# A change to a kernel

A Trainium2 kernel in Tile. Each change is traced through the code before it is run; then its result is given, and at the end why.

## The inputs

From the reference program:

~~~python
D_MODEL = 1024
BATCH = 1
SEQ = 256
DEPTH = 1
HEAD_DIM = 64
N_HEADS_MOBA = 8
N_HEADS_SB = 8
MOBA_WIDTH = N_HEADS_MOBA * HEAD_DIM
SB_WIDTH = N_HEADS_SB * HEAD_DIM
N_BRANCHES = 2
IN_WIDTH = 3 * MOBA_WIDTH + 3 * SB_WIDTH + N_BRANCHES * D_MODEL
MOBA_BLOCK = 256
MOBA_TOPK = 3
MOBA_Q_CHUNK = 16
SB_Q_BLOCK = 128
D_FF = 2816
CONV_WIDTH = 3
REL_BUCKETS = 32
REL_MAX_DIST = 128
NORM_EPS = 1e-6
NEG_INF = -1e30
DEPTH_2 = 2
GRID_W = 64
CTX_LEN = 256
EPS = 1e-6
A_WIDTH = D_MODEL // 2
A_CONV_W = 31
B_GROUPS = 4
B_WIDTH = D_MODEL // 2
B_GROUP_DIM = B_WIDTH // B_GROUPS
C_WIDTH = D_MODEL // 2
C_CONV_W = 3
N_Q_HEADS = (D_MODEL // 2) // HEAD_DIM
N_KV_HEADS = max(N_Q_HEADS // 4, 1)
Q_GROUP = N_Q_HEADS // N_KV_HEADS
ATT_WIDTH = N_Q_HEADS * HEAD_DIM
KV_WIDTH = N_KV_HEADS * HEAD_DIM
WINDOW = 128
BLOCK = 128
ROPE_BASE = 10000.0
NEG_INF_2 = -1e30
EVEN_IN = 3 * A_WIDTH + 2 * B_WIDTH
EVEN_MIX = A_WIDTH + B_WIDTH
ODD_MIX = C_WIDTH + ATT_WIDTH
def setup_inputs(seed=0):
    out = dict(first_inputs(seed))
    for name, value in second_inputs(seed + 1).items():
        if name != "x":
            out[name + "_2"] = value
    return out
def setup_inputs(seed=0):
    import zlib
    import numpy as np
    out = dict(_drawn_inputs(seed))
    spreads = {}
    factors = {'b_conv': 4.628,
     'ctx_2': 16.248,
     'c_ctx_2': 7.575,
     'e_norm_2': 8.0,
     'e_b_mod_2': 5.238,
     'e_a_conv_b_2': 8.0,
     'e_a_ln_g_2': 8.0,
     'e_a_ln_b_2': 8.0,
     'e_a_pw_b_2': 8.0,
     'o_norm_2': 7.673,
     'o_b_mod_2': 3.637,
     'o_sink_2': 8.0,
     'final_norm_2': 8.43}
    for name, (base, spread) in spreads.items():
        noise = np.random.default_rng([zlib.crc32(name.encode()), seed]).standard_normal(out[name].shape)
        drawn = base * np.exp(spread * noise) if base else spread * noise
        out[name] = __import__('jax').numpy.asarray(drawn.astype(out[name].dtype))
    for name, factor in factors.items():
        out[name] = (out[name] * factor).astype(out[name].dtype)
    return out
~~~

## The kernel

This version passes the check below. Parts that the changes do not touch are left out, as marked.

~~~python
import math
from contextlib import ExitStack, nullcontext
import numpy as np
import concourse.bass as bass
import concourse.tile as tile
from concourse import mybir
from concourse._compat import with_exitstack
F = mybir.dt.float32
R = mybir.dt.float32r
AF = mybir.ActivationFunctionType
ALU = mybir.AluOpType
PSUM = bass.MemoryType.PSUM
DRAM = bass.MemoryType.DRAM
T = 256
D = 1024
DFF = 2816
KW = {"schedule_with_timeline_sim": True}
NEG = -1e30
EPS = 1e-6
BIG = 13
FQ, FN = 2, (1, 0, 2, 2)
# ... lines 22 to 27 stand in the diff
EL = 132
CG = 1
F1 = 6
F2 = 8
OQ, ON = 3, (2, 0, 1, 2)
RLD, REL, HK = 0, 2, 3
def _bucket(n):
    n_f = np.maximum(n, 16).astype(np.float32)
    large = 16 + (np.log(n_f / np.float32(16)) / np.float32(math.log(8.0)) * np.float32(16)).astype(np.int32)
    return np.where(n < 16, n, np.minimum(large, 31))
def shape_constants():
    f = np.float32
    p = np.arange(128)
    eye = np.eye(128, dtype=f)
    tri = (p[:, None] >= p[None, :]).astype(f)
    ones = np.ones((128, 128), f)
    swap = np.zeros((128, 128), f)
    swap[p, p ^ 16] = 1.0
    stick = np.where(p[:, None] < p[None, :], 0.0, NEG).astype(f)
    z = np.zeros((128, 128), f)
    sel = np.zeros((128, 12), f)
    for j in range(8):
        sel[j::32, j] = 1.0
# ... lines 51 to 54 left out
    k_0 = np.concatenate([eye, sel, ones], axis=1).astype(f)
    k_a = np.concatenate([tri, stick, z, stick], axis=1).astype(f)
# ... lines 57 to 74 left out
    m1 = np.where(p[None, :] >= p[:, None], 0.0, NEG).astype(f)
    m0 = np.where(p[None, :] <= p[:, None], 0.0, NEG).astype(f)
    k_f = np.concatenate([m1, z, z, z, m0, z, z], axis=1).astype(f)
# ... lines 78 to 90 left out
def whole(ctx: ExitStack, tc: tile.TileContext, I, out):
    nc = tc.nc
    V, S, PE, G, Q = nc.vector, nc.scalar, nc.tensor, nc.gpsimd, nc.sync
    cp = ctx.enter_context(tc.tile_pool(name="cp", bufs=1))
    wp = ctx.enter_context(tc.tile_pool(name="wp", bufs=4))
    bp = ctx.enter_context(tc.tile_pool(name="bp", bufs=BIG))
    xp = ctx.enter_context(tc.tile_pool(name="xp", bufs=4))
    tp = ctx.enter_context(tc.tile_pool(name="tp", bufs=6))
    up = ctx.enter_context(tc.tile_pool(name="up", bufs=2))
    sp = ctx.enter_context(tc.tile_pool(name="sp", bufs=8))
    mm = ctx.enter_context(tc.tile_pool(name="mm", bufs=3, space=PSUM))
    at = ctx.enter_context(tc.tile_pool(name="at", bufs=4, space=PSUM))
# ... lines 103 to 105 left out
    def nm(s):
        uid[0] += 1
        return f"{s}_{uid[0]}"
    def big(shape, dt=F, s="b"):
        return bp.tile(shape, dt, tag="b4", name=nm(s))
    def tmp(shape, dt=F, s="t"):
        return tp.tile(shape, dt, tag="t2", name=nm(s))
    def tmp3(shape, s="t3", dt=F):
        return tp.tile(shape, dt, tag="t3", name=nm(s), bufs=4)
    def tmpw(shape, s):
        return tp.tile(shape, F, tag="ws", name=nm(s), bufs=3)
# ... lines 117 to 119 left out
    def bank(s="ps"):
        if wide[0]:
            wide[1] += 1
            if wide[1] % 2:
                return abank(s)
        return mm.tile([128, 512], F, tag="mm", name=nm(s))
    def abank(s="pa"):
        return at.tile([128, 512], F, tag="at", name=nm(s))
    def two(ap):
        return ap.rearrange("p (a b) -> p a b", a=2)
# ... lines 130 to 145 left out
    def vtrans(key, tl, n):
        ps = abank()
# ... lines 148 to 155 left out
    eye, sel, ones = k0[:, 0:128], k0[:, 128:140], k0[:, 140:268]
# ... lines 157 to 159 left out
    def tokens(src, s):
        t = [big([128, D], s=s) for _ in range(2)]
# ... lines 162 to 167 left out
        raw = wp.tile([128, 2048], F, tag="raw", name=nm("raw"), bufs=5)
# ... lines 169 to 171 left out
    def split(v, k, c, after=None):
        h = wp.tile([128, k, c], R, tag="wh", name=nm("wh"))
        l = wp.tile([128, k, c], R, tag="wl", name=nm("wl"))
        S.copy(h, v)
        with tc.issue_after(after) if after else nullcontext():
            last[0] = V.tensor_tensor(l, v, h.bitcast(F), op=ALU.subtract).ins
        return h, l
    def split_to(src, hv, lv):
        S.copy(hv, src)
        V.tensor_tensor(lv, src, hv.bitcast(F), op=ALU.subtract)
    def parts(k, s, new=big):
        nt = -(-k // 4)
        return Parts([new([128, 4, 256], R, s + "h") for _ in range(nt)],
                     [new([128, 4, 256], R, s + "l") for _ in range(nt)], 4)
    def stream(s):
        return parts(8, s, lambda shape, dt, s: xp.tile(shape, dt, tag="x", name=nm(s)))
# ... lines 188 to 193 left out
    def silu_cols(cols_ap, n, dsts):
        th = small(n, "th")
        S.activation(th, cols_ap, AF.Tanh, scale=0.5)
        V.scalar_tensor_tensor(th, th, 1.0, cols_ap, op0=ALU.add, op1=ALU.mult)
        for i, d in enumerate(dsts):
            V.tensor_scalar(d, th[:, 8 * i : 8 * i + 8], 0.5, None, op0=ALU.mult)
    ps = abank()
# ... lines 201 to 204 left out
    def flush():
        while pending:
            pending.pop(0)()
    def mod_done(dst, cps, kind, bname, g, i0, n):
# ... lines 209 to 211 left out
        if kind == "sc":
            V.scalar_tensor_tensor(dst, cps, 1.0, bc, op0=ALU.add, op1=ALU.add)
            gc = col(g, i0 % 8, n)
            V.tensor_tensor(dst, dst, gc.rearrange("p (n t) -> p n t", t=2) if n > 1 else gc, op=ALU.mult)
        else:
            V.tensor_tensor(dst, cps, bc, op=ALU.add)
# ... lines 218 to 221 left out
    for w, cz, off, b, kind, g, outs in (
# ... lines 223 to 232 left out
        ts = [cp.tile([128, 8], F, tag=nm("mc"), name=nm("mc")) for _ in outs]
        for i in range(4):
            todo.append((w, cz, off, i, b, kind, g, outs, ts))
    n_todo = len(todo)
    loaded, mod_ps = [], [None]
    def mod_load():
        spec = todo.pop(0)
        o0 = spec[2] + 256 * spec[3]
        loaded.append((spec, load(spec[0][:, o0 : o0 + 256], 8, 256)))
    def mod_mul():
        (w, cz, off, i, b, kind, g, outs, ts), raw = loaded.pop(0)
        if i == 0:
            mod_ps[0] = sm.tile([128, 512], F, tag="sm", name=nm("psm"))
        ps = mod_ps[0]
        for k in range(2):
            for q in range(4):
                PE.matmul(ps[32 * q : 32 * q + 32, 0:256], cz[:, 4 * k + q, 6 - 2 * i : 38 - 2 * i], raw[:, 4 * k + q, :],
                          start=i + k == 0, stop=i + k == 4, tile_position=(0, 32 * q), skip_group_check=True)
# ... lines 251 to 253 left out
        S.copy(ms, ps[:, 0:256])
        def finish():
            pc = abank("pmc")
            for t in range(2):
                PE.matmul(pc[:, 8 * t : 8 * t + 8], ms[:, 128 * t : 128 * t + 128], sel[:, 0:8],
                          start=t == 0, stop=True, skip_group_check=True)
            cps = pc[:, 0:16].rearrange("p (t n s) -> p n t s", t=2, s=2)
            for j, o in enumerate(outs):
                mod_done(ts[j], cps[:, :, :, j], kind, b, g, off // 128, 8)
                cols[o] = ts[j]
        pending.append(finish)
    def fill(n, limit=99):
        for _ in range(n):
            flush()
            if loaded:
                mod_mul()
            if todo and n_todo - len(todo) < limit:
                mod_load()
    def quarter():
        flush()
        mod_mul()
    def need(name):
        flush()
        while name not in cols:
            fill(1)
            flush()
    def transposed(xin, xT):
        for k2 in range(4):
            ps = abank()
            for j in range(2):
                for a in range(2):
                    k = 2 * k2 + j
                    PE.transpose(ps[:, 256 * j + 128 * a : 256 * j + 128 * a + 128],
                                 xin[a][:, 128 * k : 128 * k + 128], eye)
            if k2 % 2:
                S.copy(xT[:, 2 * k2 : 2 * k2 + 2, :], two(ps))
            else:
                V.tensor_copy(xT[:, 2 * k2 : 2 * k2 + 2, :], two(ps))
    def rstd_tokens(xin):
        ss = small(2, "ss")
        for a in range(2):
            junk = big([128, D], s="junk")
            S.activation(junk, xin[a], AF.Square, accum_out=ss[:, a : a + 1])
        V.tensor_scalar(ss, ss, 1.0 / D, EPS, op0=ALU.mult, op1=ALU.add)
# ... lines 298 to 300 left out
    class Sums:
        def __init__(self, n, m=1):
            self.ps = abank()
            self.n, self.m = n, m
            self.i = [0] * m
            self.late = []
            self.part = None
        def later(self, sl, w=0):
            self.late.append((sl, w))
        def catch_up(self):
            for sl, w in self.late:
                self.add(sl, w)
            self.late = []
        def add(self, sl, w=0):
            i = self.i[w]
            g = i % 4
            PE.matmul(self.ps[32 * g : 32 * g + 32, 256 * w : 256 * w + 256], ones[:, 0:32], sl,
                      start=w == 0 and i < 4, stop=i >= self.n - 4, tile_position=(0, 32 * g),
                      skip_group_check=True)
            self.i[w] += 1
        def collect(self):
            self.catch_up()
            w = 256 * self.m
            self.part = part = tmp([128, 512], s="part")
            S.copy(part[:, :w], self.ps[:, :w])
        def result(self, s):
            if not self.part:
                self.collect()
            part = self.part
            ps = abank()
            for t in range(2 * self.m):
                PE.matmul(ps[:, t : t + 1], part[:, 128 * t : 128 * t + 128], sel[:, s : s + 1],
                          start=t == 0, stop=True, skip_group_check=True)
            return ps[:, 0 : 2 * self.m]
    def plain_squares(c, xT, sums):
        sq = tmp([128, 256], s="sq")
        S.activation(sq, xT[:, c], AF.Square)
        sums.later(sq)
    def rstd_of(mean_sq, n=2):
        ve = small(n, "ve")
        V.tensor_scalar(ve, mean_sq, EPS, None, op0=ALU.add)
        r = small(n, "rstd")
        G.tensor_tensor(r, ve, nhalf[:, 0:n], op=ALU.pow)
        return r
    def spread(r):
        ps = abank()
        dg = tmp([128, 2, 128], s="dg")
        V.tensor_tensor(dg, eye[:, None, :].to_broadcast([128, 2, 128]), r[:, :, None].to_broadcast([128, 2, 128]),
                        op=ALU.mult)
        PE.matmul(ps[:, 0:256], ones, dg.rearrange("p a b -> p (a b)"), start=True, stop=True)
        return ps[:, 0:256]
    def modulated(xT, rb, A, B, X, ks=range(8)):
        us = {}
        def low(k):
            newest[0] = V.scalar_tensor_tensor(X.l(k), us[k], B[:, k : k + 1], X.h(k).bitcast(F), op0=ALU.add,
                                               op1=ALU.subtract).ins
        for k in ks:
            u = us[k] = tmp([128, 256], s="um")
            V.scalar_tensor_tensor(u, xT[:, k], A[:, k : k + 1], rb, op0=ALU.mult, op1=ALU.mult)
            S.activation(X.h(k), u, AF.Identity, bias=B[:, k : k + 1])
# ... lines 361 to 363 left out
    def mac_b(dst, h, l, c, X, k, kk, first, last):
        wh, wl = h[:, kk, c : c + 128], l[:, kk, c : c + 128]
        PE.matmul(dst, wh, X.h(k), start=first, stop=False, skip_group_check=True)
        PE.matmul(dst, wh, X.l(k), start=False, stop=False, skip_group_check=True)
        PE.matmul(dst, wl, X.h(k), start=False, stop=last, skip_group_check=True)
    def run(gen, n=9999):
        for _ in range(n):
            if next(gen, 1) == 1:
                return
    def gen_b(src, nk, Xs, evac, hook=None, prime=False, first=0):
        ncol = src.shape[1]
        wid = min(512 if nk == 4 else 256, ncol)
        kc = min(nk, 8)
        ns = len(Xs)
        for c in range(0, ncol, wid):
            raws = [(k0_, min(kc, nk - k0_)) for k0_ in range(0, nk, kc)]
            pss = None
            for k0_, kn in raws:
                rv = load(src[128 * k0_ : 128 * (k0_ + kn), c : c + wid], kn, wid)
                per = min(1024 // kc, wid)
                if pss is None:
                    pss = [bank() for _ in range(wid // 128 * ns // 2)]
                if prime and c == 0:
                    hls = [split(rv[:, :, s0 : s0 + per], kn, per) for s0 in range(0, wid, per)]
                    yield
                    for kk in range(kn):
                        for ct, (h, l) in enumerate(hls):
                            mac_b(pss[0][:, 256 * ct : 256 * ct + 256], h, l, 0, Xs[0], kk, kk,
                                  kk == 0 and ct == 0, kk == nk - 1)
                        if kk < kn - 1:
                            yield
                    evac(1, pss[0])
                    yield
                    continue
                for s0 in range(0, wid, per):
                    h, l = split(rv[:, :, s0 : s0 + per], kn, per)
                    for j in range(per // 128):
                        ct = s0 // 128 + j
                        for n in range(kn):
                            kk = (n + first) % kn
                            k = k0_ + kk
                            for i, X in enumerate(Xs):
                                u = ct * ns + i
                                dst = pss[u // 2][:, 256 * (u % 2) : 256 * (u % 2) + 256]
                                mac_b(dst, h, l, 128 * j, X, k, kk, k0_ + n == 0 and u % 2 == 0, k0_ + n == nk - 1)
                            if n < kn - 1:
                                yield
                        if k0_ + kn == nk and (ns == 2 or ct % 2 == 1):
                            evac(c // 128 + ct, pss[(ct * ns + ns - 1) // 2])
                        yield
                if hook:
                    hook()
    def proj_b(*a, **kw):
        run(gen_b(*a, **kw))
    def gen_a(src, Xs, evac, hook=None):
        pss = [bank() for _ in range(2)] + [abank() for _ in range(2 * len(Xs) - 2)]
        for c in range(2):
            raw = load(src[512 * c : 512 * c + 512, :], 4, 512)
            for s in range(2):
                h, l = split(raw[:, 2 * s : 2 * s + 2, :], 2, 512)
                for kk in range(2):
                    mac_a(pss, Xs, h[:, kk], l[:, kk], 4 * c + 2 * s + kk)
                    yield
            if hook:
                hook()
        for i, p in enumerate(pss):
            evac(i, p)
    def proj_a(*a, **kw):
        run(gen_a(*a, **kw))
    def weave(gen, *acts):
        for n, *fs in acts:
            run(gen, n)
            for f in fs:
                f()
        run(gen)
    def mac_a(pss, Xs, wh, wl, k):
        for i, p in enumerate(pss):
            X, t0 = Xs[i // 2], 128 * (i % 2)
            xh, xl = X.h(k)[:, t0 : t0 + 128], X.l(k)[:, t0 : t0 + 128]
# ... lines 443 to 446 left out
    X = stream("xm")
    A_m = cp.tile([128, 8], F, tag="A_m", name="A_m")
    B_m = cp.tile([128, 8], F, tag="B_m", name="B_m")
    win = I["w_in"][0]
    v0, v1 = tmp([128, 128], s="v0"), tmp([128, 128], s="v1")
    def ada_load(k):
        res = []
        for i in range(2):
# ... lines 455 to 457 left out
            res.append(t)
        return res
    def ada_products(raws, early=False):
        ps = sm.tile([128, 512], F, tag="sm", name=nm("psm"))
        for k in range(4):
            for q in range(4):
                kk = 4 * (q % 2) + k
                PE.matmul(ps[32 * q : 32 * q + 32, 0:128], cz1[:, kk, 6:38], raws[q // 2][:, kk, :],
                          start=k == 0, stop=k == 3, tile_position=(0, 32 * q))
        ms = tmp([128, 128], s="msb")
        (V.tensor_copy if early else S.copy)(ms, ps[:, 0:128])
        return ms
    def ada_use(k, ms):
        ps = abank()
# ... lines 472 to 474 left out
        modulated(xT, rb, A_m, B_m, X, [k])
    def win_load(k):
        return load(win[128 * k : 128 * k + 128, 0:1536], 1, 1536)
    def win_qk(k):
        h, l = hl[k][0]
        dst = [acc_q[ct // 2][:, 256 * (ct % 2) : 256 * (ct % 2) + 256] for ct in range(8)]
        for ct in range(8):
            w = h[:, 0, 128 * ct : 128 * ct + 128]
            PE.matmul(dst[ct], w, X.h(k), start=k == 0 and ct % 2 == 0, stop=False, skip_group_check=True)
            PE.matmul(dst[ct], w, X.l(k), start=False, stop=False, skip_group_check=True)
        for ct in (0, 1, 4, 5, 2, 3, 6, 7):
            PE.matmul(dst[ct], l[:, 0, 128 * ct : 128 * ct + 128], X.h(k), start=False, stop=k == 7,
                      skip_group_check=True)
            if k == 7 and ct % 2 == 1:
                o, i = (qa if ct < 4 else ka_)[:, ct % 4 - 1 : ct % 4 + 1, :], two(acc_q[ct // 2])
                if ct < 4:
                    V.tensor_scalar(reverse(o), blocks(i), 0.125, None, op0=ALU.mult)
                else:
                    (V.tensor_copy if ct == 5 else S.copy)(o, i)
    def win_v(k):
        h, l = hl[k][1]
        mac_a(acc_v, [X], h[:, 0], l[:, 0], k)
# ... lines 497 to 503 left out
    def split_win(k, after=None):
# ... lines 505 to 516 left out
    rbp = spread(rx)
# ... lines 518 to 522 left out
    acc_q = [bank() for _ in range(3)] + [abank()]
    acc_v = [abank() for _ in range(2)]
    with tc.manual_schedule(engines={PE.engine, Q.engine}):
        for i in range(8):
            if i == 7:
                va = big([128, 2, 512], s="va")
                qa = big([128, 4, 256], s="qa")
                ka_ = big([128, 4, 256], s="ka")
# ... lines 531 to 541 left out
            if i == RLD:
                ka = tmpw([128, 512], "kap")
                Q.dma_start(ka, I["k_a"])
                tri, stick = ka[:, 0:128], ka[:, 128:512]
                kb = big([32, 768], s="kb")
                Q.dma_start(kb, I["k_b"])
                rl = tmp([8, 32], s="rl")
                Q.dma_start(rl, I["rel_bias"])
            if i == REL:
                ps = abank()
# ... lines 552 to 554 left out
                ps = abank()
                PE.matmul(ps[:8, :384], rlT, kb[:, 0:384], start=True, stop=True)
                bz = tmp([8, 384], s="bz")
                V.tensor_tensor(bz, ps[:8, :384], kb[:8, 384:768], op=ALU.add)
                dr = dp.tile([8, 384], F, tag="dr", name="dr")
                Q.dma_start(dr, bz)
            if i == HK:
                hk = [big([128, 4, 256], s="hk") for _ in range(2)]
# ... lines 563 to 566 left out
                vtrans(5, v1, n1)
                silu_cols(vT[5][:, 0:16], 16, [cz2[:, :, 6], cz2[:, :, 7]])
    for i in range(2):
        S.copy(va[:, i], acc_v[i])
    cT = cp.tile([128, 8, 256], F, tag="cT", name="cT")
    c_in = tokens(I["ctx_2"], "cin")
    rbc = cp.tile([128, 256], F, tag="rbc", name="rbc")
    def qk_proj(c0, scale, s):
        o = big([128, 4, 256], s=s)
        def ev(ct, ps):
            V.tensor_scalar(o[:, ct - 1 : ct + 1, :], two(ps), scale, None, op0=ALU.mult)
        return o, gen_b(win[:, c0 : c0 + 512], 8, [X], ev)
    def pv_pair(hp, v, pT, X_o, rev=False):
        ps = abank()
        for j in range(2):
            hc = 128 * hp + 64 * j
            PE.matmul(ps[64 * j : 64 * j + 64, 0:256], v[:, 0, hc : hc + 64], pT[:, j, 0:256],
                      start=True, stop=False, tile_position=(0, 64 * j), skip_group_check=True)
        for j in range(2):
            hc = 128 * hp + 64 * j
            PE.matmul(ps[64 * j : 64 * j + 64, 128:256], v[:, 1, hc : hc + 64], pT[:, j, 256:384],
                      start=False, stop=True, tile_position=(0, 64 * j), skip_group_check=True)
# ... lines 589 to 594 stand in the diff
            for j in range(2):
                p = slice(64 * j, 64 * j + 64)
                PE.matmul(qp[j][:, o : o + n], qa[p, hp, t : t + 128], ka_[p, hp, 0:n], start=first, stop=True,
                          tile_position=(64 * j, 0), skip_group_check=True)
        s = tmp3([128, 768], "s")
        m = small(4, "m")
        views = []
        for j in range(2):
            h = 2 * hp + j
            gh = hk[h // 4][:, h % 4, :]
            views.append((s[:, 384 * j : 384 * j + 128], qp[j][:, 0:128], gh[:, 128:256]))
            views.append((s[:, 384 * j + 128 : 384 * j + 384], qp[j][:, 128:384], gh))
        for i, (o, a, b) in enumerate(views):
            V.tensor_tensor_reduce(out=o, in0=a, in1=b, op0=ALU.add, op1=ALU.max, accum_out=m[:, i : i + 1],
                                   scale=1.0, scalar=-3e38)
        V.tensor_scalar(m, m, -1.0, None, op0=ALU.mult)
        den = small(4, "den")
        for i, (o, a, b) in enumerate(views):
            S.activation(o, o, AF.Exp, bias=m[:, i : i + 1], accum_out=den[:, i : i + 1])
        V.reciprocal(den, den)
        for i, (o, a, b) in enumerate(views):
            V.tensor_scalar(o, o, den[:, i : i + 1], None, op0=ALU.mult)
        return s
    def moba_2(hp, s):
        pT = tmp3([128, 2, 384], "pT")
        for j in range(2):
            ps = abank()
# ... lines 622 to 624 left out
            S.copy(pT[:, j], ps[:, 0:384])
        return pT
    def moba_3(hp, pT):
        pv_pair(hp, va, pT, XA, True)
    def steps(n, *stages):
        vals = [None] * n
        for i in range(n + len(stages) - 1):
            for d, f in enumerate(stages):
# ... lines 633 to 635 left out
    def load_quarters(n):
        def f():
            assert not loaded
            for _ in range(n):
                mod_load()
        return f
    def paced(gen, n):
        with tc.issue_after(last[0]):
            run(gen, n)
    def stages(*fs):
        vals = {}
        def at(d, i):
            def f():
                vals[i] = fs[d](i, vals[i]) if d else fs[d](i)
            return f
        return [lambda i, d=d: at(d, i) for d in range(len(fs))]
    vr = big([128, 4, 128], s="vr")
    vn = [vrows(vr[:, i], specs, i + 1) for i, specs in enumerate((
        [("b_conv", r128(I["b_conv"][0])), ("o_b", r128(I["o_b_mod_2"][0])),
         ("a_b", r128(I["e_a_conv_b_2"][0])), ("ln_g", r128(I["e_a_ln_g_2"][0])),
         ("ln_b", r128(I["e_a_ln_b_2"][0])), ("pw_b", r128(I["e_a_pw_b_2"][0])),
         ("c_w", I["o_c_conv_w_2"][0].rearrange("t (n p) -> (t n) p", p=128)),
         ("fin", r128(I["final_norm_2"]))],
        [("w_c0", r128(I["w_conv"][0, 0])), ("w_c1", r128(I["w_conv"][0, 1]))],
        [("w_c2", r128(I["w_conv"][0, 2]))],
        [("a_w", I["e_a_conv_w_2"][0].rearrange("t (n p) -> (t n) p", p=128))]))]
    def turn_vectors():
        for i in range(4):
# ... lines 664 to 728 stand in the diff
        need("sc_ec")
        XC = parts(8, "xc")
        modulated(cT, rbc, cols["sc_ec"], cols["sh_ec"], XC)
        valc = big([128, 4, 256], s="valc")
        def ev_valc(ct, ps):
            V.tensor_copy(valc[:, ct - 1 : ct + 1, :], two(ps))
        proj_b(ewin[:, 0:512], 8, [XC], ev_valc, hook=f3)
        run(conv_glu(XC, Uc, valc, 0, hook=f3))
        return XC, valc
    def conv_glu(X, U, val, i, hook=None, prime=False):
        c0 = 2 * i
        G.memset(U[:, c0 : c0 + 2, 0:15], 0.0)
        G.memset(U[:, c0 : c0 + 2, 271:286], 0.0)
        def ev(ct, ps):
            ct += c0
            t = tmp([128, 2, 256], s="ag")
            S.activation(t, two(ps), AF.Tanh, scale=0.5)
            V.scalar_tensor_tensor(U[:, ct - 1 : ct + 1, 15:271], t, 1.0, val[:, ct - 1 : ct + 1, :],
                                   op0=ALU.add, op1=ALU.mult)
        return gen_b(ewin[:, 512 + 256 * i : 768 + 256 * i], 8, [X], ev, hook=hook, prime=prime)
    def conv_taps(U, cv, cs=range(4)):
        for c in cs:
            acc = cv[:, c]
            V.tensor_scalar(acc, U[:, c, 0:256], col("a_w", c), col("a_b", c), op0=ALU.mult, op1=ALU.add)
            yield
            for t in range(1, 31):
                V.scalar_tensor_tensor(acc, U[:, c, t : t + 256], col("a_w", 4 * t + c), acc,
# ... lines 756 to 766 stand in the diff
            V.tensor_tensor(cc, cc, mean[:, None, :].to_broadcast([128, 2, 256]), op=ALU.subtract)
            sq = tmpw([128, 2, 256], "sq")
            S.activation(sq, cc, AF.Square)
            for j in range(2):
                sums.add(sq[:, j])
        rb = spread(rstd_of(sums.result(11)))
        for c in range(4):
            u = cv[:, c]
            V.tensor_tensor(u, u, rb, op=ALU.mult)
            S.activation(u, u, AF.Silu, scale=col("ln_g", c), bias=col("ln_b", c))
            split_to(u, LU.h(c), LU.l(c))
    wide[0] = True
    XM = parts(8, "mix")
    f3 = lambda: fill(1, 20 - FQ)
    ctaps = iter(())
    def mixed(cg):
        c0 = 256 * cg
        def tanh_to(t):
            return lambda ct, ps: S.activation(t, two(ps), AF.Tanh, scale=0.5)
        def ev_a(ct, ps):
            V.scalar_tensor_tensor(m, ta, 1.0, two(ps), op0=ALU.add, op1=ALU.mult)
        def ev_b(ct, ps):
            V.scalar_tensor_tensor(tb, tb, 1.0, two(ps), op0=ALU.add, op1=ALU.mult)
            V.tensor_tensor(tb, tb, m, op=ALU.add)
            split_to(tb, XM.hs(2 * cg, 2), XM.ls(2 * cg, 2))
        if cg < 2:
            ta = ga[:, 2 * cg : 2 * cg + 2, :]
        else:
            ta = tmp([128, 2, 256], s="ta")
            proj_b(win[:, 3072 + c0 : 3328 + c0], 8, [X], tanh_to(ta), hook=lambda: (paced(ctaps, 6), f3()))
# ... lines 797 to 799 left out
        proj_b(win[:, 4096 + c0 : 4352 + c0], 8, [X], tanh_to(tb), hook=lambda: (paced(ctaps, 6), f3()))
        proj_b(I["w_br_sb"][0][:, c0 : c0 + 256], 4, [XB], ev_b, hook=lambda: paced(ctaps, 6))
    for cg in range(4):
        mixed(cg)
        if cg == CG:
            XC, valc = ctx_in()
            cvc = big([128, 4, 256], s="cvc")
            ctaps = conv_taps(Uc, cvc, (0, 1))
    need("gt_m")
    def residual(xT, gate, sums, squares):
        def ev(ct, ps):
            sums.catch_up()
            for j in range(2):
                c = ct - 1 + j
                V.scalar_tensor_tensor(xT[:, c], ps[:, 256 * j : 256 * j + 256], gate[:, c : c + 1], xT[:, c],
                                       op0=ALU.mult, op1=ALU.add)
                squares(c, xT, sums)
        return ev
    sums = Sums(8)
    g = gen_b(I["w_out"][0], 8, [XM], residual(xT, cols["gt_m"], sums, plain_squares))
    weave(g, (FL[0], f3), (FL[1], f3), (FL[2], f3, flush), (FL[3], load_quarters(FQ)))
    glu = conv_glu(XC, Uc, valc, 1, prime=True)
    run(glu, 1)
    X = stream("xf")
    XH = parts(22, "hf")
    wup = I["w_up"][0]
    def conv3(c0, ps, dst):
        for j in range(2):
            c = c0 + j
            p = ps[:, 256 * j : 256 * j + 256]
            S.activation(dst[:, j], p, AF.Identity, scale=col("w_c2", c), bias=col("b_conv", c))
            V.scalar_tensor_tensor(dst[:, j, 1:], p[:, :-1], col("w_c1", c), dst[:, j, 1:],
                                   op0=ALU.mult, op1=ALU.add)
            V.scalar_tensor_tensor(dst[:, j, 2:], p[:, :-2], col("w_c0", c), dst[:, j, 2:],
                                   op0=ALU.mult, op1=ALU.add)
    def up_val(i, prime=False):
        val = tmp([128, 2, 256], s="val")
        return val, gen_b(wup[:, 256 * i : 256 * i + 256], 8, [X], lambda ct, ps: conv3(2 * i, ps, val), prime=prime)
    def up_gate(i, val, prime=False):
        def ev(ct, ps):
            gt = tmp([128, 2, 256], s="gate")
            conv3(22 + 2 * i, ps, gt)
            S.activation(gt, gt, AF.Gelu_apprx_tanh)
            V.tensor_tensor(gt, gt, val, op=ALU.mult)
            split_to(gt, XH.hs(2 * i, 2), XH.ls(2 * i, 2))
        return gen_b(wup[:, DFF + 256 * i : DFF + 256 * i + 256], 8, [X], ev, prime=prime,
                     hook=lambda: (paced(ctaps, 1), fill(1, 26)))
    val, g = up_val(0, True)
    engines = pe | {V.engine, S.engine}
    with tc.manual_schedule(engines=engines):
# ... lines 850 to 852 left out
        sums.collect()
        quarter()
        run(glu, FN[1])
        r = rstd_of(sums.result(10))
# ... lines 857 to 859 left out
        flush()
        rb = spread(r)
        run(glu, FN[3])
        modulated(xT, rb, cols["sc_f"], cols["sh_f"], X)
        gate = up_gate(0, val, True)
        run(gate, 1)
        for _ in range(8):
# ... lines 867 to 880 left out
    sums = Sums(8, 2)
    def both_squares(c, xT, sums):
        sq = tmp([128, 2, 256], s="sq")
        S.activation(sq[:, 0], xT[:, c], AF.Square)
        S.activation(sq[:, 1], xT[:, c], AF.Square, scale=col("g_final", c))
        for w in range(2):
            sums.later(sq[:, w], w)
    g = gen_b(I["w_down"][0], 22, [XH], residual(xT, cols["gt_f"], sums, both_squares), hook=lambda: paced(ctaps, 5))
    run(g, EL)
    for _ in range(EN):
# ... lines 891 to 894 left out
    valx = big([128, 4, 256], s="valx")
    ag_ = cp.tile([128, 8], F, tag="Ag", name="Ag")
    V.tensor_tensor(ag_, cols["sc_e"], col("g_final", 0, 8), op=ALU.mult)
    X = stream("xe")
    abh = tmp3([128, 2, 512], "abh", R)
    abl = tmp3([128, 2, 512], "abl", R)
    def fourier_weights(i):
        ps = abank()
        PE.matmul(ps, kd[:, 128 * i : 128 * i + 128], fw.rearrange("p g e -> p (g e)"), start=True, stop=True)
        split_to(ps, abh[:, i], abl[:, i])
    gx = gen_b(ewin[:, 0:512], 8, [X], lambda ct, ps: S.copy(valx[:, ct - 1 : ct + 1, :], two(ps)),
               hook=lambda: fill(1, 30), prime=True)
    ve = small(4, "ve")
    r12 = small(4, "r12")
    with tc.manual_schedule(engines=engines):
        run(gx, 1)
        flush()
        mod_mul()
        fourier_weights(0)
        sums.collect()
        flush()
        mod_mul()
        res = sums.result(10)
        V.tensor_scalar(ve[:, 0:2], res[:, 0:2], EPS, None, op0=ALU.add)
        V.scalar_tensor_tensor(ve[:, 2:4], ve[:, 0:2], EPS, res[:, 2:4], op0=ALU.mult, op1=ALU.add)
        G.tensor_tensor(r12, ve, nhalf, op=ALU.pow)
        fourier_weights(1)
        flush()
        if EN > 2:
            mod_mul()
        rb2 = spread(r12[:, 2:4])
        modulated(xT, rb2, ag_, cols["sh_e"], X, range(4))
        flush()
        modulated(xT, rb2, ag_, cols["sh_e"], X, range(4, 8))
    LC = parts(4, "lc")
    fh = tmp3([128, 2, 512], "fh", R)
    fo = tmp3([128, 2, 512], "fo", R)
    for k in range(2):
        kct = tmp([128, 512], s="kc")
        Q.dma_start(kct, I["k_c"][:, 512 * k : 512 * k + 512])
        split_to(kct, fh[:, k], fo[:, k])
    wide[0] = False
    run(gx)
    for i in range(2):
        if i == XP:
            XC = parts(8, "xc")
            modulated(cT, rbc, cols["sc_ec"], cols["sh_ec"], XC)
        run(conv_glu(X, Ux, valx, i, lambda: fill(1, 32)))
    cvx = big([128, 4, 256], s="cvx")
    xtaps = conv_taps(Ux, cvx)
    def silu_gate(c0):
        sg = [big([128, 2, 512], s="sg") for _ in range(2)]
        def ev(ct, ps):
            o = sg[ct // 2][:, ct % 2]
            S.activation(o, ps, AF.Silu)
        proj_b(ewin[:, c0 : c0 + 512], 8, [X, XC], ev, hook=lambda: (paced(xtaps, 14), fill(1, 36)))
# ... lines 951 to 955 left out
    bvh = [big([128, 2, 512], R, s="bvh") for _ in range(2)]
    bvl = [big([128, 2, 512], R, s="bvl") for _ in range(2)]
    proj_a(ewin[:, 1536:2048], [XC, X], lambda i, ps: split_to(ps, bvh[1 - i // 2][:, i % 2], bvl[1 - i // 2][:, i % 2]),
           hook=lambda: (paced(xtaps, 14), fill(1, 36)))
    if LNP == 1:
        layer_norm(cvc, LC)
    YC, Y = (Parts([None, big([128, 4, 256], R, s + "h")], [None, big([128, 4, 256], R, s + "l")], 4)
# ... lines 963 to 965 left out
    def fourier_1(i):
        s, g = units[i]
        ps = bank()
# ... lines 969 to 973 left out
        ph = tmp([128, 512], R, "ph")
        pl = tmp([128, 512], R, "pl")
        split_to(ps, ph, pl)
# ... lines 977 to 979 left out
    def fourier_2(i, v):
        s, g = units[i]
        ph, pl = v
        if g % 2 == 0:
            yps[0] = abank()
        d = yps[0][:, 256 * (g % 2) : 256 * (g % 2) + 256]
        for j in range(2):
            ah, al = abh[:, j, 128 * g : 128 * g + 128], abl[:, j, 128 * g : 128 * g + 128]
            xh, xl = ph[:, 256 * j : 256 * j + 256], pl[:, 256 * j : 256 * j + 256]
            PE.matmul(d, ah, xh, start=g % 2 == 0 and j == 0, stop=False, skip_group_check=True)
            PE.matmul(d, ah, xl, start=False, stop=False, skip_group_check=True)
            PE.matmul(d, al, xh, start=False, stop=j == 1, skip_group_check=True)
        if g % 2:
            P = (Y, YC)[s]
            t = tmp([128, 2, 256], s="yb")
            V.tensor_tensor(t, two(yps[0]), sgb[g // 2][:, :, 256 * s : 256 * s + 256], op=ALU.mult)
            split_to(t, P.hs(3 + g, 2), P.ls(3 + g, 2))
    fourier = steps(8, fourier_1, fourier_2)
    def own(P, s):
        P.hi[0], P.lo[0] = big([128, 4, 256], R, s + "h"), big([128, 4, 256], R, s + "l")
    def pointwise(L, P, s):
        def ev(ct, ps):
            t = tmp([128, 2, 256], s="ya")
            for j in range(2):
                c = ct - 1 + j
                V.scalar_tensor_tensor(t[:, j], ps[:, 256 * j : 256 * j + 256], col("pw_b", c),
                                       sga[c // 2][:, c % 2, 256 * s : 256 * s + 256], op0=ALU.add, op1=ALU.mult)
            split_to(t, P.hs(ct - 1, 2), P.ls(ct - 1, 2))
        proj_b(I["e_a_pw_w_2"][0], 4, [L], ev)
    run(fourier, 5)
    fill(1, 36)
# ... lines 1011 to 1014 left out
    LX = parts(4, "lx")
    layer_norm(cvx, LX)
    rb1 = spread(r12[:, 0:2])
# ... lines 1018 to 1020 left out
    sums_c = Sums(8)
    f4 = lambda: fill(1, 40 - OQ)
    weave(gen_b(I["e_w_out_2"][0], 8, [YC], residual(cT, cols["gt_ec"], sums_c, plain_squares)),
          (16, f4), (16, f4), (16, f4))
    own(Y, "y")
    XK = parts(8, "xk")
    sums_x = Sums(8)
    with tc.manual_schedule(engines=pe):
        pointwise(LX, Y, 0)
        g = gen_b(I["e_w_out_2"][0], 8, [Y], residual(xT, cols["gt_e"], sums_x, plain_squares), first=4)
        run(g, 2)
        sums_c.collect()
        run(g, 4)
        r = rstd_of(sums_c.result(10))
        run(g, 7)
        rb = spread(r)
        xk_part = lambda k: lambda: modulated(cT, rb, cols["sc_oc"], cols["sh_oc"], XK, range(k, k + 2))
        weave(g, (3, f4, xk_part(0)), (8, xk_part(2)), (8, f4, xk_part(4)), (8, xk_part(6)), (5, f4, flush),
              (3, load_quarters(OQ)))
    win = I["o_w_in_2"][0]
    rope = big([128, 640], s="rope")
    Q.dma_start(rope, I["k_e"])
    msk = big([128, 896], s="msk")
# ... lines 1044 to 1048 left out
    def roped(raw, dst, n):
        ps = abank()
# ... lines 1051 to 1057 left out
        V.tensor_tensor(dst, dst, t, op=ALU.add)
    def gen_perm(c0, evac):
        ps = None
        raws = [load(win[512 * half : 512 * half + 512, c0 : c0 + 512], 4, 512) for half in range(2)]
        for t in range(4):
            h = wp.tile([128, 8, 128], R, tag="wh", name=nm("wh"))
            l = wp.tile([128, 8, 128], R, tag="wl", name=nm("wl"))
            for half in range(2):
# ... lines 1066 to 1068 left out
                split_to(v, hv, lv)
# ... lines 1070 to 1078 left out
    def stacked(src, first, second):
        S.copy(first[0:64], src[0:64])
        V.tensor_tensor(first[64:128], src[0:64], first[0:64].bitcast(F), op=ALU.subtract)
        S.copy(second[64:128], src[64:128])
        V.tensor_tensor(second[0:64], src[64:128], second[64:128].bitcast(F), op=ALU.subtract)
    def doubled(src, first, second, low):
        S.copy(first[0:64], src[0:64])
        S.copy(second[64:128], src[64:128])
        S.copy(first[64:128], src[0:64])
        S.copy(second[0:64], src[64:128])
        V.tensor_tensor(low[0:64], src[0:64], first[0:64].bitcast(F), op=ALU.subtract)
        V.tensor_tensor(low[64:128], src[64:128], second[64:128].bitcast(F), op=ALU.subtract)
    def keys_values(Xk, s):
        c = slice(256 * s, 256 * s + 256)
        def ev(ct, ps):
            if s:
                doubled(ps[:, 0:256], kA[:, c], kB[:, c], kl[:, c])
            else:
                kr.append(tmp([128, 256], s="kr"))
                S.copy(kr[0], ps[:, 0:256])
            S.copy(vt[:, c], ps[:, 256:512])
# ... lines 1100 to 1105 left out
        ps = abank()
# ... lines 1107 to 1119 left out
    with tc.manual_schedule(engines=engines):
# ... lines 1121 to 1133 left out
        for _ in range(8):
# ... lines 1135 to 1141 left out
        S.activation(qr[t], ps, AF.Copy, scale=0.125)
# ... lines 1143 to 1147 left out
    def win_1(u):
        t, j, qt = u // 4, u // 2 % 2, u % 2
        h = t + 4 * j
        ps = abank()
        q = (qA, qB)[j][:, t, 128 * qt : 128 * qt + 128]
        PE.matmul(ps, q, (kA, kB)[j], start=True, stop=False)
# ... lines 1154 to 1157 left out
        V.tensor_tensor_reduce(out=s, in0=ps, in1=mk, op0=ALU.add, op1=ALU.max, accum_out=m,
                               scale=1.0, scalar=-3e38)
        V.tensor_scalar(m, m, sink[:, h : h + 1], -1.0, op0=ALU.max, op1=ALU.mult)
        den, es = small(1, "wd"), small(1, "we")
        S.activation(s, s, AF.Exp, bias=m, accum_out=den)
        S.activation(es, sink[:, h : h + 1], AF.Exp, bias=m)
        V.tensor_tensor(den, den, es, op=ALU.add)
        V.reciprocal(den, den)
        V.tensor_scalar(s, s, den, None, op0=ALU.mult)
# ... lines 1167 to 1177 left out
        ps = abank()
# ... lines 1179 to 1197 left out
        V.tensor_tensor(o, o, two(ps), op=ALU.mult)
# ... lines 1199 to 1210 left out
    with tc.manual_schedule(engines=pe):
# ... lines 1212 to 1235 left out
    sums = Sums(8)
# ... lines 1237 to 1250 left out
        raw = wp.tile([128, 8, 256], F, tag="raw", name=nm("raw"), bufs=5)
# ... lines 1252 to 1255 left out
        ps = bank()
# ... lines 1257 to 1302 left out
~~~

## The check

Each version is built for the chip and then run in the instruction-level simulator with its race detector on. The run must end, and the outputs must be finite and agree with the reference within bounds. A version can fail by a data race, a semaphore race, a deadlock, NaN or inf, wrong values, a read of memory that it has not written, or a refusal by the build. The simulator fills memory that was never written with NaN and refuses most reads of bytes that still belong to an earlier tile. Tile gives a tile its slot at its first write; tiles of one tag take their slots in the order in which the code first writes them, while other ready work may be reordered; a deadlock over slots is found when the kernel is built.

## Change 1, to the kernel above

~~~diff
--- before.py
+++ after.py
@@ -22,6 +22,10 @@
 EN = 3
 QN = 10, 4, 7, 4, 4, 3
 WN = 4, 4
+AT = (0, 0, 10, 14, 14, 21, 25, 25, 34, 38, 47, 51,
+      32, 32, 34, 36, 38, 46, 49, 58,
+      56, 62, 78, 84, 97, 86, 101, 92, 106, 112, 120, 126)
+FT = (0, 4, 13, 19, 28, 34, 42, 60, 74, 94, 116)
 FL = 16, 16, 10, 6
 LNP = 0
 XP = 0
@@ -589,6 +593,7 @@
         src, h, l = ps[:, None, 0:256], X_o.hs(hp, 1), X_o.ls(hp, 1)
         split_to(*((reverse(src), blocks(h), blocks(l)) if rev else (src, h, l)))
     XA = parts(4, "oa")
+    qb = kb_ = None
     def moba_1(hp):
         qp = [abank(), abank()]
         for o, t, n, first in ((0, 0, 128, True), (128, 128, 256, False)):
@@ -664,65 +669,102 @@
             vtrans(i + 1, vr[:, i], vn[i])
         V.tensor_scalar(vT[4], vT[4], 0.5, None, op0=ALU.mult)
     m1, m2, m3 = stages(moba_1, moba_2, moba_3)
-    f1 = lambda: fill(1, F1)
-    pe = {PE.engine}
-    with tc.manual_schedule(engines=pe):
-        m1(0)()
-        m1(1)()
-        f1()
-        qb, g = qk_proj(1536, 0.125, "qb")
-        weave(g, (4, f1), (6, m2(0)), (3, f1), (1, m3(0), m1(2)), (5, f1), (2, m2(1)), (4, m3(1), m1(3)), (3, f1))
-        transposed(c_in, cT)
-        sums = Sums(8)
-        norm = []
-        def squares(k):
-            sums.catch_up()
-            for j in range(4):
-                plain_squares(k + j, cT, sums)
-        kb_, g = qk_proj(2048, 1.0, "kb")
-        squares(0)
-        weave(g, (2, f1, m2(2)), (2, lambda: squares(4)), (2, m3(2)), (1, sums.catch_up), (3, f1), (1, sums.catch_up), (3, lambda: norm.append(rstd_of(sums.result(10)))), (1, f1, m2(3)),
-              (2, lambda: S.copy(rbc, spread(norm[0]))), (2, m3(3)), (3, f1), (4, flush, turn_vectors))
-    vb = big([128, 2, 512], s="vb")
-    XB = parts(4, "ob")
+    tr = big([128, 256], R, s="tr")
+    S.copy(tr[:, 0:128], tri)
+    S.copy(tr[:, 128:256], ones)
     def stick_1(hp):
         zs = tmp3([128, 2, 384], "zs")
+        qp = [abank(), abank()]
+        for o, t, n, q0, first in ((0, 0, 256, 0, True), (256, 128, 128, 128, False)):
+            for j in range(2):
+                p = slice(64 * j, 64 * j + 64)
+                PE.matmul(qp[j][:, o : o + n], kb_[p, hp, t : t + 128], qb[p, hp, q0 : q0 + n], start=first, stop=True,
+                          tile_position=(64 * j, 0), skip_group_check=True)
         for j in range(2):
-            ps = abank()
-            qh = qb[64 * j : 64 * j + 64, hp, :]
-            kh = kb_[64 * j : 64 * j + 64, hp, :]
-            PE.matmul(ps[:, 0:256], kh[:, 0:128], qh, start=True, stop=True, skip_group_check=True)
-            PE.matmul(ps[:, 256:384], kh[:, 128:256], qh[:, 128:256], start=False, stop=True, skip_group_check=True)
-            V.tensor_tensor(zs[:, j], ps[:, 0:384], stick, op=ALU.add)
+            V.tensor_tensor(zs[:, j], qp[j][:, 0:384], stick, op=ALU.add)
         l = tmp3([128, 2, 384], "lg")
         S.activation(l, zs, AF.Abs)
         S.activation(l, l, AF.Exp, scale=-1.0)
         S.activation(l, l, AF.Ln, bias=1.0)
         V.scalar_tensor_tensor(l, zs, 0.0, l, op0=ALU.max, op1=ALU.add)
-        return zs, l
-    def stick_2(hp, zl):
-        zs, l = zl
-        for j in range(2):
-            ps = abank()
-            PE.matmul(ps[:, 0:256], tri, l[:, j, 0:256], start=True, stop=False, skip_group_check=True)
-            PE.matmul(ps[:, 128:256], ones, l[:, j, 256:384], start=False, stop=True, skip_group_check=True)
-            PE.matmul(ps[:, 256:384], tri, l[:, j, 256:384], start=False, stop=True, skip_group_check=True)
-            V.tensor_tensor(zs[:, j], zs[:, j], ps[:, 0:384], op=ALU.subtract)
+        lh = big([128, 2, 384], R, "lh")
+        ll = big([128, 2, 384], R, "ll")
+        split_to(l, lh, ll)
+        return zs, lh, ll
+    def stick_2(hp, v):
+        zs, lh, ll = v
+        pa, pb = abank(), abank()
+        for i, x in enumerate((lh, ll)):
+            PE.matmul(two(pa), tr[:, 0:128], x[:, :, 0:256], start=i == 0, stop=False, skip_group_check=True)
+        for i, x in enumerate((lh, ll)):
+            PE.matmul(two(pa)[:, :, 128:256], tr[:, 128:256], x[:, :, 256:384], start=False, stop=i == 1,
+                      skip_group_check=True)
+        for i, x in enumerate((lh, ll)):
+            PE.matmul(two(pb[:, 0:256]), tr[:, 0:128], x[:, :, 256:384], start=i == 0, stop=i == 1,
+                      skip_group_check=True)
+        V.tensor_tensor(zs[:, :, 0:256], zs[:, :, 0:256], two(pa), op=ALU.subtract)
+        V.tensor_tensor(zs[:, :, 256:384], zs[:, :, 256:384], two(pb[:, 0:256]), op=ALU.subtract)
         S.activation(zs, zs, AF.Exp)
         return zs
     def stick_3(hp, zs):
         pv_pair(hp, vb, zs, XB)
-    ga = big([128, 4, 256], s="ga")
-    g0 = gen_b(win[:, 3072:3584], 8, [X], lambda ct, ps: S.activation(ga[:, ct - 1 : ct + 1, :], two(ps), AF.Tanh, scale=0.5))
+    XB = vb = ga = None
+    norm = {}
+    def proj_qb():
+        nonlocal qb
+        qb, g = qk_proj(1536, 0.125, "qb")
+        return g
+    def proj_kb():
+        nonlocal kb_
+        kb_, g = qk_proj(2048, 1.0, "kb")
+        return g
+    def proj_vb():
+        nonlocal vb, XB
+        vb = big([128, 2, 512], s="vb")
+        XB = parts(4, "ob")
+        return gen_a(win[:, 2560:3072], [X], lambda i, ps: S.copy(vb[:, i], ps))
+    def proj_ga():
+        nonlocal ga
+        ga = big([128, 4, 256], s="ga")
+        def ev(ct, ps):
+            S.activation(ga[:, ct - 1 : ct + 1, :], two(ps), AF.Tanh, scale=0.5)
+        return gen_b(win[:, 3072:3584], 8, [X], ev)
+    sums = Sums(8)
+    def squares(k):
+        def f():
+            sums.catch_up()
+            for j in range(2):
+                plain_squares(k + j, cT, sums)
+        return f
+    def ctx_rstd():
+        norm["r"] = rstd_of(sums.result(10))
+    def ctx_spread():
+        S.copy(rbc, spread(norm["r"]))
+    def ctx_turn():
+        transposed(c_in, cT)
     tc.keep_in_program_order(S.preload_act_table_set("natural_log_exp_and_others"))
+    pe = {PE.engine}
+    m1, m2, m3 = stages(moba_1, moba_2, moba_3)
     s1, s2, s3 = stages(stick_1, stick_2, stick_3)
-    f2 = lambda: fill(1, F2)
+    f1 = lambda: fill(1)
+    acts = [m1(0), m1(1), m2(0), m3(0), m1(2), m2(1), m3(1), m1(3), m2(2), m3(2), m2(3), m3(3),
+            ctx_turn, squares(0), squares(2), squares(4), squares(6), ctx_rstd, ctx_spread, turn_vectors,
+            s1(0), s1(1), s2(0), s2(1), s3(0), s1(2), s3(1), s1(3), s2(2), s2(3), s3(2), s3(3)]
+    acts += [f1] * len(FT)
     with tc.manual_schedule(engines=pe):
-        s1(0)()
-        weave(gen_a(win[:, 2560:3072], [X], lambda i, ps: S.copy(vb[:, i], ps)),
-              (2, s1(1)), (2, f2), (1, s2(0)), (2, s2(1)))
-        weave(g0,
-              (5, s3(0), s1(2)), (4, s3(1), s1(3)), (2, f2), (4, s2(2)), (4, s2(3)), (4, s3(2)), (4, f2), (3, s3(3)))
+        step = 0
+        todo_acts = sorted(zip(AT + FT, range(len(acts))))
+        for make, w in ((proj_qb, 1), (proj_kb, 1), (proj_vb, 4), (proj_ga, 1)):
+            g = make()
+            more = True
+            while more:
+                while todo_acts and todo_acts[0][0] <= step:
+                    acts[todo_acts.pop(0)[1]]()
+                more = next(g, 1) != 1
+                step += w if more else 0
+        for _, k in todo_acts:
+            acts[k]()
+        flush()
     ewin = I["e_w_in_2"][0]
     Uc = up.tile([128, 4, 286], F, tag="u", name="Uc")
     def ctx_in():
@@ -756,11 +798,14 @@
                                        op0=ALU.mult, op1=ALU.add)
                 yield
     def layer_norm(cv, LU):
+        sums = Sums(4)
+        for c in range(4):
+            sums.add(cv[:, c])
+        sums.collect()
         ps = abank()
-        for c in range(4):
-            PE.matmul(ps[:, 0:256], ones, cv[:, c], start=c == 0, stop=c == 3)
+        PE.matmul(ps[:, 0:256], ones, sums.part[:, 0:256], start=True, stop=True)
         mean = tmpw([128, 256], "mean")
-        S.activation(mean, ps[:, 0:256], AF.Copy, scale=1.0 / 512)
+        S.activation(mean, ps[:, 0:256], AF.Copy, scale=1.0 / (32 * 512))
         sums = Sums(4)
         for h in range(2):
             cc = cv[:, 2 * h : 2 * h + 2, :]
~~~

### Trace

1. Hunks in the diff's order.
 - Constants: `AT` (32 entries) and `FT` (11 entries) are step numbers.
 - `qb = kb_ = None` is bound before the closures.
 - New `tr`, [128,256] float32r, tag `b4` (13 slots).
 - `stick_1`: score matmuls stay row tiles into two `at` banks, with the two halves `j` now interleaved. `zs` and `l` stay in tag `t3` (4 slots), and new `lh`, `ll` go into `b4`.
 - `stick_2`: two `at` banks, float32r operands.
 - The four weaves become one loop over `proj_qb`, `proj_kb`, `proj_vb`, `proj_ga`, with acts placed by step. `vb`, `XB` and `ga` are now made inside the makers. The fills lose their limits of 6 and 8.
 - `layer_norm`: the mean goes through `Sums(4)` and one `ones` matmul.

2. Lengths of the lists. The first twelve acts are moba, the next eight are the context ones plus `turn_vectors`, and the last twelve are the stick stages. That makes 32, as in `AT`, and `[f1] * len(FT)` adds 11. `zip(AT + FT, range(len(acts)))` loses nothing.

3. Step counts. `gen_b` over 512 columns with `nk` 8 has `wid` 256 and `per` 128, so four column tiles of 8 yields: 32 steps. `qb` covers steps 0 to 32, `kb_` 32 to 64. `gen_a` yields 2·2·2 = 8 times, at weight 4, so `proj_vb` covers 64 to 96. `ga` covers 96 to 128. Its `evac` calls, the `S.copy(vb[:, i], ps)`, come after the eighth yield, thus after the acts up to step 96.

4. Are names and data ready for each act? `s1(0)` at 56 reads `kb_[:, 0]`, evacuated at 48. `s1(1)` at 62 reads `kb_[:, 1]`, from the same evacuation. `s1(2)` at 86 and `s1(3)` at 92 come after 64. `s3(0)` at 97 comes after the `vb` copies. The closures see `nonlocal` values already set. Data order in the code closes.

5. Stick arithmetic. In `stick_1`, columns 0:256 hold key block 0 against all queries, and 256:384 hold key block 1 against queries 128:256: the old layout. Each half `j` has its own bank, which respects the PSUM warning in the Trainium skill about different row tiles writing one bank. The second matmul's `start=False` meets clear bits in 256:384 and overwrites. In `stick_2`, `pa` gets tri·(block 0) for both heads, then ones·(block 1) added on columns 128:256, and `pb` gets tri·(block 1). `lh` plus `ll` restores the fp32 value, and 0/1 weights are kept by float32r. Values close.

6. `layer_norm` mean. `add` with `i` = 0..3 writes quadrant `32 * g`, each of its 32 rows holding the column sum of one `c`. `ones` over all 128 rows sums 32 times the total, and `1.0 / (32 * 512)` undoes that. Bits are cleared per quadrant and bank, so the four starts do not disturb each other. `part` is written for 0:256 before it is read. This closes.

7. Fills and biases. Before `turn_vectors` at 58, `FT` gives 0, 4, 13, 19, 28, 34, 42: seven fills. The preamble's loads are in left-out lines, so the exact quarter count there cannot be formed. Starting from none, seven fills give six multiplies, one completed set of four, as under the old limit of 6. No fault is shown here.

8. `b4` slots by the printed lines. At the start `va`, `qa`, `ka_`, two `hk`, two `c_in`, `vr` and `tr` make 9. `XA` (2) at 14 and `qb` at 16 make 12. `hk`, `qa` and `ka_` are released by `m1(3)` at 25, and `c_in` at 32, before `kb_` at 48. Around step 92: `tr`, `XA` 2, `qb`, `kb_` and four of `lh`/`ll` make 9 of 13. The number of slots is enough. The first-write order matters later: `lh`, `ll` of hp 3 (step 92) precede `vb` (after 96).

9. `t3` slots, `bufs=4`, moba part. `s` of hp 0 and 1, then `pT` 0 releases `s` 0; the same pattern up to `m3(3)` at 51. At most three are live. This closes, and the tag is empty before 56.

10. `t3` slots, stick part, hp by hp.
 - Step 56: `zs`0, `l`0. `l`0 is released after `split_to(l, lh, ll)`.
 - Step 62: `zs`1, `l`1; then `l`1 is released. Live: `zs`0, `zs`1.
 - Steps 78 and 84: `stick_2` works in `zs` in place and returns it, so both stay live.
 - Step 86: `zs`2, `l`2 bring the count to four; `l`2 is then released, leaving three.
 - Step 92: `zs`3 takes the fourth slot. `l`3 is first written by `S.activation(l, zs, AF.Abs)` and needs a fifth.
 `zs`0 is released only after `stick_3(0)`, at 97, and `zs`1 only after 101.

11. Can `l`3 simply wait while other engines go on to `s3(0)`? The PE queue is in program order, and nothing that PE issues between 92 and 97 needs `l`3: the rest of `gen_a` needs weights and `X`. So the t3 wait alone would resolve if `s3(0)` could run. Its `PE.matmul(ps[64 * j : 64 * j + 64, 0:256], v[:, 0, hc : hc + 64], ...)` reads `vb`. `vb` is a `big` tile of tag `b4`, first written by the copies after step 96. Tiles of one tag are first written in code order, and `lh`3 and `ll`3 precede `vb` in `b4`. `lh`3 is written by `S.copy(hv, src)` from `l`3.

12. The circle: `l`3 waits for the slot of `zs`0; that slot waits for `s3(0)`; `s3(0)` waits for `vb`; `vb` may not be first written before `lh`3; `lh`3 waits for `l`3. Do other releases break it? `zs`1 leaves through `s3(1)`, which also reads `vb`. `zs`2 needs `s2(2)` at 106, then `s3(2)`, also reading `vb`; `zs`3 likewise follows `lh`3. None of the four slots can come free. Free space in `b4` does not help, since order and not space blocks `vb`.

13. Cross-check against the former order: `s3(0), s1(2)` and `s3(1), s1(3)` were paired, so a `zs` was consumed before each new pair, and `vb` was written before `s3(0)` with no `b4` tile made from `l` ahead of it. The peak was four: `zs` and `l` for two values of hp. The new `AT` puts `s1(2)` at 86 and `s1(3)` at 92, both before 97, which creates the fifth demand.

14. Weighing. Data order, stick arithmetic, mean and `b4` count close. Fills have an unseen part but show no fault. The slot circle over `t3` and `b4` rests on printed sizes and step numbers and holds on every schedule that keeps first-write order per tag. The forecast is a deadlock found while the kernel is built, before any value exists.

Verdict before the run: it deadlocks (chance of passing: 7 in 100).

### Result

The version deadlocked.

~~~text
DeadlockException: Deadlock detected!
Tile pc_1217_8466 (needed by I-8467, InstMemset from kernel.py::1233) is waiting for a slot of tag 'u' of pool 'up' (bufs=2); all of that tag's slots are held by Uc_1780, Ux_5557.
Tile wh_342_1789 (needed by I-1791, InstTensorCopy from kernel.py::179) is waiting for a slot of tag 'wh' of pool 'wp' (bufs=4); all of that tag's slots are held by wh_316_1602, wh_320_1644, wh_328_1698, wh_332_1743.
Tile raw_352_1889 (needed by I-1890, InstDMACopy from kernel.py::174) is waiting for a slot of tag 'raw' of pool 'wp' (bufs=5); all of that tag's slots are held by raw_312_1594, raw_330_1722, raw_340_1786, raw_345_1819, raw_351_1887.
Tile lg_307_1563 (needed by I-1564, InstActivation from kernel.py::686) is waiting for a slot of tag 't3' of pool 'tp' (bufs=4); all of that tag's slots are held by zs_258_1343, zs_271_1410, zs_296_1526, zs_304_1554.
If the tiles on a line above must be live at the same time, raise bufs= for their tag or give some of them another tag.
  line 1344, in kernel: with _tile.TileContext(nc, **KW) as tc:
~~~

## Trying a fix

Steps 10 to 12 found it: `lg_307_1563`, at I-1564, is their `l`3, and `zs_258`, `zs_271`, `zs_296`, `zs_304` fill the four `t3` slots. `s1(3)` must follow `s3(0)`; moving its `AT` entry needs no extra memory, unlike a fifth slot.

~~~diff
--- before.py
+++ after.py
@@ -25,5 +25,5 @@
 AT = (0, 0, 10, 14, 14, 21, 25, 25, 34, 38, 47, 51,
       32, 32, 34, 36, 38, 46, 49, 58,
-      56, 62, 78, 84, 97, 86, 101, 92, 106, 112, 120, 126)
+      56, 62, 78, 84, 97, 86, 101, 98, 106, 112, 120, 126)
 FT = (0, 4, 13, 19, 28, 34, 42, 60, 74, 94, 116)
 FL = 16, 16, 10, 6
~~~

At 98, `vb` and `XB` already precede `lh`3 in `b4`, and `s3(0)` at 97 frees `zs`0. Then `zs`1, `zs`2, `zs`3 and `l`3 fit `t3`. `b4` holds 12 of 13 by the printed lines: `tr`, `XA` 2, `qb`, `kb_`, `vb`, `XB` 2 and four `lh`/`ll`; `ga` comes after `s2(2)` at 106. `s2(3)` stays at 112. What remains is a hidden fault in later or left-out code, which weighs less. Chance of passing: 83 in 100.

The patched version passed the check.

The run confirms that the build ends and every check passes; the patched version was not run on a chip. The patch cures the fault for the check. It gives up only the place of `s1(3)` among the products of `proj_vb`: that act now falls among those of `proj_ga`. A fifth `t3` buffer is another place to mend, which no run tested and whose space left-out lines decide.

## Why change 1 failed

The deciding rule is stated with the check: tiles of one tag are first written in the order in which the code writes them. Free space in `b4` therefore cannot let `vb` pass a tile made from a blocked `l`. The message does not name `vb`, so that link is recounted from the code.

On a chip. The build stops while the instructions are being ordered, so no program exists and nothing reaches a chip.

The trace in hindsight. The forecast was right, and steps 10 to 12 decided it. The message confirms the slot half; the `b4` half is not printed in it, though the patched version, which only moves `s1(3)` past `s3(0)`, fits. Step 7 rested on left-out lines for the preamble's loads. Step 11 listed only the rest of `gen_a` between 92 and 97; the fill of step 94 and the first products of `proj_ga` also fall there, and neither needs `l`3. The pass of the patched version settles the open doubts on fills, stick arithmetic and the mean in the simulator.

To carry over. When a change moves stages of a software pipeline, count the live tiles of each tag at every act; where one more is wanted than there are slots, follow what must run to free one, including tiles of another tag whose first write comes later in the code.
